# A change to a kernel

A Trainium2 kernel in Tile. Each change is traced through the code before it is run; then its result is given, and at the end why.

## The inputs

From the reference program:

~~~python
D_MODEL = 1024
BATCH = 1
SEQ = 256
DEPTH = 2
EPS = 1e-6
ROPE_THETA = 500000.0
POOL_GROUPS = 4
POOL_WINDOWS = (2, 4, 8, 16)
POOL_GROUP_DIM = D_MODEL // 8
POOL_WIDTH = POOL_GROUPS * POOL_GROUP_DIM
NSA_HEADS = D_MODEL // 128
NSA_KV_GROUPS = 2
NSA_HEAD_DIM = 64
NSA_ROT_DIM = NSA_HEAD_DIM // 4
NSA_WIDTH = NSA_HEADS * NSA_HEAD_DIM
NSA_KV_WIDTH = NSA_KV_GROUPS * NSA_HEAD_DIM
CMP_BLOCK = 32
CMP_STRIDE = 16
SEL_BLOCK = 64
SEL_TOPK = 16
WINDOW = 512
Q_BLOCK = 128
GLA_HEADS = 4
GLA_DK = D_MODEL // 16
GLA_DV = D_MODEL // 8
GLA_GATE_RANK = 16
GLA_TAU = 16.0
GLA_CHUNK = 64
GLA_WIDTH = GLA_HEADS * GLA_DV
N_BRANCHES = 3
BRANCH_WIDTH = D_MODEL // 2
D_FF = 4 * D_MODEL
PLE_DIM = 256
IN_SIZES = (POOL_WIDTH, NSA_WIDTH, 6 * NSA_KV_WIDTH, 3 * NSA_HEADS, GLA_HEADS * GLA_DK, GLA_HEADS * GLA_DK, GLA_WIDTH, GLA_GATE_RANK, GLA_WIDTH, N_BRANCHES * D_MODEL)
IN_WIDTH = sum(IN_SIZES)
kernel_name = "hybrid_pool_nsa_gla_gated_merge"
~~~

The reference program's inputs, by name, type and shape:

~~~text
x: float32 [1, 256, 1024]
p: float32 [2, 1, 256, 256]
positions: int32 [1, 256]
norm_mix: float32 [2, 1024]
w_in: float32 [2, 1024, 6440]
pool_w: float32 [2, 4, 128, 128]
pool_scale: float32 [2, 512]
cmp_pos_k: float32 [2, 32, 64]
cmp_w_k: float32 [2, 2048, 64]
cmp_pos_v: float32 [2, 32, 64]
cmp_w_v: float32 [2, 2048, 64]
gla_w_gate: float32 [2, 16, 256]
gla_b_gate: float32 [2, 256]
gla_norm: float32 [2, 128]
w_branch: float32 [2, 3, 512, 1024]
w_out: float32 [2, 1024, 1024]
norm_ffn: float32 [2, 1024]
w_ff1: float32 [2, 1024, 4096]
w_ff2: float32 [2, 4096, 1024]
norm_ple: float32 [2, 1024]
w_ple_gate: float32 [2, 1024, 1024]
w_ple_proj: float32 [2, 256, 1024]
norm_final: float32 [1024]
~~~

## The kernel

This version passes the check below. Parts that the changes do not touch are left out, as marked.

~~~python
import numpy as np
import concourse.bass as bass
import concourse.tile as tile
from concourse import mybir
F32 = mybir.dt.float32
F32R = mybir.dt.float32r
I32 = mybir.dt.int32
U32 = mybir.dt.uint32
AF = mybir.ActivationFunctionType
ALU = mybir.AluOpType
AX = mybir.AxisListType
PSUM = bass.MemoryType.PSUM
D = 1024
DEPTH = 2
EPS = 1e-6
NEG = -3.0e38
TAU_INV = 1.0 / 16.0
MAGIC = float(0x5F3759DF + 0x40000000 - 0x400000)
TWO_PI = 6.283185307179586
POOL_WINDOWS = (2, 4, 8, 16)
C_U, C_Q, C_KV, C_QK, C_V, C_AR, C_GM = 0, 512, 1024, 1816, 2328, 2840, 3368
K_ID, K_CAUS, K_GLA, K_CMP, K_SEL, K_INV, K_N = 0, 128, 256, 384, 416, 418, 426
RAW_BUFS = 3
HL_BUFS = 8
W_BUFS = 47
PREP_AHEAD = 5
LOAD_AHEAD = 4
LAST = 256
SEQ = "baqkvGuHIghi"
def _two_pi_parts():
    parts, rest = [], TWO_PI
    for lsb in (6, 15, 24):
        q = np.floor(rest * 2.0 ** lsb) / 2.0 ** lsb
        parts.append(float(q))
        rest -= q
    parts.append(float(np.float32(rest)))
    return parts
# ... lines 38 to 62 left out
    def __init__(self, src, slots=4, cols=512):
        self.src, self.slots, self.cols = src, slots, cols
        self.raw = None
        self.half = {}
class Group:
    quiet = False
    def __init__(self, unit, pairs, acc, first, last, post=None, cols=None):
        self.unit, self.pairs, self.acc, self.cols = unit, pairs, acc, cols or slice(0, unit.cols)
        self.first, self.last, self.post = first, last, post
class Columns:
    def __init__(self, unit, c, rhs, acc, first, last, post=None):
        self.unit, self.c, self.rhs, self.acc, self.first, self.last, self.post = unit, c, rhs, acc, first, last, post
class Hook:
    def __init__(self, fn):
        self.fn = fn
class Box:
    pass
def trunk(tc, x, p, positions, norm_mix, w_in, pool_w, pool_scale, cmp_pos_k, cmp_w_k, cmp_pos_v,
          cmp_w_v, gla_w_gate, gla_b_gate, gla_norm, w_branch, w_out, norm_ffn, w_ff1, w_ff2,
          norm_ple, w_ple_gate, w_ple_proj, norm_final, cst, pmat, out):
    nc = tc.nc
    mm = nc.tensor.matmul
    act = nc.scalar.activation
    tt = nc.vector.tensor_tensor
    ts = nc.vector.tensor_scalar
    stt = nc.vector.scalar_tensor_tensor
    from contextlib import ExitStack
    es = ExitStack()
    with es:
        cp = es.enter_context(tc.tile_pool(name="cp", bufs=1))
        wp = es.enter_context(tc.tile_pool(name="wp", bufs=W_BUFS))
        rp = es.enter_context(tc.tile_pool(name="rp", bufs=RAW_BUFS))
        hp = es.enter_context(tc.tile_pool(name="hp", bufs=HL_BUFS))
        gp = es.enter_context(tc.tile_pool(name="gp", bufs=1))
        sp = es.enter_context(tc.tile_pool(name="sp", bufs=2))
        pp = es.enter_context(tc.tile_pool(name="pp", bufs=8, space=PSUM))
        es.enter_context(tc.manual_schedule())
        serial = [0]
        def nm(s):
            serial[0] += 1
            return f"{s}{serial[0]}"
        def wt(dt=F32):
            return wp.tile([128, 512], dt, tag="w", name=nm("w"))
        def ps():
            return pp.tile([128, 512], F32, tag="ps", name=nm("ps"))
        def small(n, tag, bufs=2, dt=F32):
            return sp.tile([128, n], dt, tag=tag, name=nm(tag), bufs=bufs)
        load = nc.sync.dma_start
        h = [cp.tile([128, D], F32, name=f"h{t}") for t in range(2)]
        con = cp.tile([128, K_N], F32, name="con")
# ... lines 113 to 115 left out
        rst = cp.tile([128, 512], F32, name="rst")
        cols = cp.tile([128, 108], F32, name="cols")
        mixg = cp.tile([128, 16], F32, name="mixg")
        rope = cp.tile([128, 2, 2, 8], F32, name="rope")
        kbd = cp.tile([128, 32], F32, name="kbd")
        kbs = cp.tile([128, 64], F32R, name="kbs")
        final_gain = gp.tile([128, D], F32, name="final_gain")
        def gain(key, k):
            kind, i = key
            c = 8 * i + k
            return mixg[:, c:c + 1] if kind == "mix" else cols[:, {"ffn": 76, "ple": 92}[kind] + c:][:, 0:1]
        def prefetch(u):
            u.raw = rp.tile([128, u.slots, u.cols], F32, tag="raw", name=nm("raw"))
            if isinstance(u.src, list):
                for part, src in u.src:
                    load(u.raw[part], src)
            else:
                load(u.raw, u.src)
        def high(u, i):
            a, b = 2 * i, min(2 * i + 2, u.slots)
            hi = hp.tile([128, b - a, u.cols], F32R, tag="hi", name=nm("hi"))
            lo = hp.tile([128, b - a, u.cols], F32R, tag="lo", name=nm("lo"))
            act(hi, u.raw[:, a:b, :], AF.Copy)
            u.half[i] = (hi, lo)
        def low(u, i):
            a, b = 2 * i, min(2 * i + 2, u.slots)
            hi, lo = u.half[i]
            tt(lo, u.raw[:, a:b, :], hi.bitcast(F32), op=ALU.subtract)
        def newton(y, nh, tmp, engine=None, wide=False):
# ... lines 145 to 158 left out
        def square_half(s, t, c):
            junk = wt()
            act(junk, h[t][:, c * 512:(c + 1) * 512], AF.Square, scale=1.0 / 32, accum_out=s[:, c:c + 1])
            if c == 0:
                ts(s[:, 2:3], s[:, 0:1], EPS, None, op0=ALU.add)
        def rstd(s):
            ts(s[:, 3:4], s[:, 1:2], s[:, 2:3], -0.5, op0=ALU.add, op1=ALU.mult)
            newton(s[:, 4:5], s[:, 3:4], s[:, 5:6])
        def split_t(src, scale=1.0):
            q = ps()
            for k in range(4):
                nc.tensor.transpose(q[:, k * 128:(k + 1) * 128], src[:, k * 128:(k + 1) * 128], ident)
            return split(q, scale)
        def split(q, scale=1.0):
            hi, lo = wt(F32R), wt(F32R)
            act(hi, q, AF.Copy, scale=scale)
            if scale == 1.0:
                tt(lo, q, hi.bitcast(F32), op=ALU.subtract)
            else:
                stt(lo, q, scale, hi.bitcast(F32), op0=ALU.mult, op1=ALU.subtract)
            return hi, lo
        aT = {}
        rms, half_rms = {}, {}
        def turned(t, c):
            q = ps()
            for k in range(4):
                nc.tensor.transpose(q[:, k * 128:(k + 1) * 128], h[t][:, c * 512 + k * 128:c * 512 + (k + 1) * 128], ident)
            return q
        def gained(q, key, c, out):
            for part in range(2):
                for k in range(4):
                    src, g = q[:, k * 128:(k + 1) * 128], gain(key, 4 * c + k)
                    if part == 0:
                        act(out(0, k), src, AF.Copy, scale=g)
                    else:
                        stt(out(1, k), src, g, out(0, k).bitcast(F32), op0=ALU.mult, op1=ALU.subtract)
        def norm_t(t, key, cs=(0, 1), early=()):
            for c in cs:
                parts = wt(F32R), wt(F32R)
                aT.setdefault((key, t), []).append(parts)
                gained(early[0] if early else turned(t, c), key, c, lambda part, k: parts[part][:, k * 128:(k + 1) * 128])
        def norm_x(t, key, X):
            for c in range(2):
                gained(turned(t, c), key, c,
                       lambda part, k: X[4 * c + k][:, (2 * part + t) * 128:(2 * part + t + 1) * 128])
        def norm_s(t, key):
            s = small(8, "st", 6)
            for c in range(2):
                square_half(s, t, c)
            rstd(s)
            if key[0] == "ffn":
                tt(s[:, 6:7], s[:, 4:5], s[:, 4:5], op=ALU.mult)
            else:
                ts(s[:, 6:7], s[:, 4:5], 0.5, None, op0=ALU.mult)
            rms[key, t] = s[:, 4:5]
            half_rms[key, t] = s[:, 6:7]
        def lhs_of(parts, k):
            hi, lo = parts[k // 4]
            s = slice((k % 4) * 128, (k % 4) * 128 + 128)
            return hi[:, s], lo[:, s]
        sides = []
        def start(name, gen):
            sides.append([name, gen, 0])
        def pump():
            for s in sides:
                s[2] -= 1
            for s in list(sides):
                if s[2] <= 0:
                    sides.remove(s)
                    try:
                        s[2] = next(s[1]) or 1
                        sides.append(s)
                    except StopIteration:
                        pass
                    return
        def finish(name):
            for s in list(sides):
                if s[0] == name:
                    for _ in s[1]:
                        pass
                    sides.remove(s)
        items = []
        units = []
        def unit(src, slots=4, cols_=512):
            return Unit(src, slots, cols_)
        def col_unit(w, r0, c0, n):
            return unit(w[r0:r0 + 512, c0:c0 + n].rearrange("(k p) n -> p k n", p=128), 4, n)
        def rows_of(key):
            return lambda t, k: lhs_of(aT[key, t], k)
        def chunk(key, us, post, n=512, ts_=(0, 1), kts=8):
            res = []
            for t in ts_:
                box = Box()
                gs = []
                for j, u in enumerate(us):
                    pairs = [(s, (lambda t=t, k=4 * j + s: lhs_of(aT[key, t], k))) for s in range(4)]
                    gs.append(Group(u, pairs, (box, n), j == 0, j == len(us) - 1,
                                    (lambda t=t, b=box: post(t, b.ps)) if j == len(us) - 1 else None))
                res.append(gs)
            return res
        def rope_setup():
            pf = small(2, "posf", 1)
            nc.vector.tensor_copy(pf, pi_)
            inv = con[:, K_INV:K_INV + 8]
            b = [small(16, f"rp{i}", 1) for i in range(5)]
# ... lines 264 to 269 left out
            def nearest(dst, src):
                ts(dst, src, 1.0 / TWO_PI, big, op0=ALU.mult, op1=ALU.add)
                ts(dst, dst, big, None, op0=ALU.subtract)
            def less(k, part):
                stt(r, k, -part, r, op0=ALU.mult, op1=ALU.add)
# ... lines 275 to 296 left out
        def rotate(xv, t):
            tmp = wt().rearrange("p (a n c j) -> p a n c j", a=4, n=8, c=2)
            xr = xv[:, :, 0:16].rearrange("p n (c j) -> p n c j", c=2)
            for a in range(2):
                tt(tmp[:, a], xr, rope[:, t, a][:, None, None, :].to_broadcast([128, 8, 2, 8]), op=ALU.mult)
            tt(xr[:, :, 0], tmp[:, 0, :, 0], tmp[:, 1, :, 1], op=ALU.subtract)
            tt(xr[:, :, 1], tmp[:, 0, :, 1], tmp[:, 1, :, 0], op=ALU.add)
        def pool_gen(L, i):
# ... lines 305 to 311 left out
            for gpair in range(2):
                q = ps()
                for gg in range(2):
                    g = 2 * gpair + gg
                    c = slice(g * 128, (g + 1) * 128)
                    o = gg * 256
                    mm(q[:, o:o + 128], L.u[0][:, c], pmt[0][:, c], start=True, stop=True)
                    mm(q[:, o + 128:o + 256], L.u[0][:, c], pmt[1][:, c], start=True, stop=False)
                    mm(q[:, o + 128:o + 256], L.u[1][:, c], pmt[2][:, c], start=False, stop=True)
                s = wt()
                act(s, q, AF.Copy)
# ... lines 323 to 325 left out
            for t in range(2):
                q = ps()
                for g in range(4):
                    o = (g % 2) * 256 + t * 128
                    mm(q[:, g * 128:(g + 1) * 128], pw[:, g * 128:(g + 1) * 128], pooled[g // 2][:, o:o + 128],
                       start=True, stop=True)
                s = wt()
                sc = cols[:, i * 4:(i + 1) * 4][:, :, None].to_broadcast([128, 4, 128])
# ... lines 334 to 336 left out
        def att_gen(L, i):
# ... lines 338 to 343 left out
            for t in range(2):
                nc.gpsimd.memset(pbd[t], 0.0)
            kz = [(wt(F32R), wt(F32R)) for _ in range(2)]
            for g in range(2):
                for part in kz[g]:
                    nc.gpsimd.memset(part[(1 - g) * 64:(2 - g) * 64].bitcast(F32), 0.0)
            yield 2
            xs = [wt() for _ in range(2)]
            xv = [xt.rearrange("p (l v g n) -> p l v g n", l=8, v=2, g=2) for xt in xs]
            for a in range(2):
                nc.gpsimd.memset(xv[a][:, :, :, :, 15:16], 0.0)
            for kv in range(2):
                src = (L.k, L.v)[kv]
# ... lines 357 to 363 left out
                for r in range(2):
                    P = slice(64 * r, 64 * r + 64)
# ... lines 366 to 382 left out
            for g in range(2):
                G = slice(g * 64, g * 64 + 64)
# ... lines 385 to 387 left out
            q = ps()
            for l in range(16):
                mm(q[:, 0:64], wkv[l // 4][:, l % 4, :], xs[l // 8][:, (l % 8) * 64:(l % 8 + 1) * 64],
                   start=(l == 0), stop=(l == 15))
            nc.vector.tensor_copy(kbd[0:64, 0:16], q[0:64, 0:16])
            kk = small(16, "kk", 1)
            nc.vector.tensor_copy(kk[0:64], q[0:64, 16:32])
            vT = small(128, "vT", 1)
            nc.vector.tensor_copy(vT[64:128].rearrange("p (i e) -> p i e", i=4),
                                  q[64:128, 32:64][:, None, :].to_broadcast([64, 4, 32]))
            yield 1
            q = ps()
            nc.tensor.transpose(q[:, 0:64], vT[64:128, :], ident[64:128, 64:128])
            q2 = ps()
            mm(q2[64:128, 0:16], ident[0:64, 0:64], kk[0:64], start=True, stop=True)
            nc.vector.tensor_copy(kbd[64:128, 16:32], q2[64:128, 0:16])
            for part in range(2):
                dst = kbs[:, part * 32:(part + 1) * 32]
                if part == 0:
                    nc.vector.tensor_copy(dst, kbd)
                else:
                    tt(dst, kbd, kbs[:, 0:32].bitcast(F32), op=ALU.subtract)
            vbd = small(128, "vbd", 1)
            tt(vbd.rearrange("p (n d) -> p n d", n=2), q[:, 0:64][:, None, :].to_broadcast([128, 2, 64]),
               con[:, K_SEL:K_SEL + 2][:, :, None].to_broadcast([128, 2, 64]), op=ALU.mult)
            yield 2
            sums = [small(16, "sums", 2) for _ in range(2)]
            def weigh(ev, sm, th):
                ts(sm, sm, 1e-30, None, op0=ALU.max)
                nc.vector.reciprocal(sm, sm)
                stt(sm, th, 1.0, sm, op0=ALU.add, op1=ALU.mult)
                tt(ev, ev, sm[..., None].to_broadcast(list(ev.shape)), op=ALU.mult)
            ce = []
            for t in range(2):
                q = ps()
                for a in range(4):
                    A, o = slice(a * 128, (a + 1) * 128), q[:, a * 32:(a + 1) * 32]
                    mm(o, qT[t][0][:, A], kbs[:, 0:32], start=True, stop=False)
                    mm(o, qT[t][0][:, A], kbs[:, 32:64], start=False, stop=False)
                    mm(o, qT[t][1][:, A], kbs[:, 0:32], start=False, stop=True)
                e = small(128, "ce", 2)
                ev = e.rearrange("p (n c) -> p n c", n=8)
                tt(ev, q[:, 0:128].rearrange("p (n c) -> p n c", n=8),
                   con[:, K_CMP + 16 * t:K_CMP + 16 * (t + 1)][:, None, :].to_broadcast([128, 8, 16]), op=ALU.add)
                mx = small(8, "cmx", 2)
                nc.vector.tensor_reduce(mx, ev, axis=AX.X, op=ALU.max)
                ts(mx, mx, 0.5 * NEG, None, op0=ALU.max)
                tt(ev, ev, mx[:, :, None].to_broadcast([128, 8, 16]), op=ALU.subtract)
                act(e, e, AF.Exp)
                sm = small(8, "csm", 2)
                nc.vector.tensor_reduce(sm, ev, axis=AX.X, op=ALU.add)
                weigh(e.rearrange("p (i g c) -> p i g c", i=4, g=2), sm.rearrange("p (i g) -> p i g", i=4),
                      L.gate[t].rearrange("p (g i j) -> p i g j", g=2, j=3)[:, :, :, 0])
                ce.append(e)
                yield 5
            yield 1
            q = ps()
            for t in range(2):
                nc.tensor.transpose(q[:, t * 128:(t + 1) * 128], ce[t], ident)
            oT = []
            for t in range(2):
                for a in range(4):
                    nc.vector.tensor_copy(pbd[t][32 * a:32 * a + 32, a * 128:(a + 1) * 128],
                                          q[32 * a:32 * a + 32, t * 128:(t + 1) * 128])
                yield 1
            work = [(0, g, (2 * a, 2 * a + 1)) for a in range(2) for g in range(2)]
            work += [(1, g, (a,)) for a in range(4) for g in range(2)]
            st = [None] * len(work)
            def scores(n):
                t, g, hs = work[n]
                nk = 128 * (t + 1)
                q = ps()
                for a, hd in enumerate(hs):
                    o = q[:, a * 256:(a + 1) * 256].rearrange("p (b k) -> p b k", b=2) if t == 0 else q
                    A = slice(hd * 128, (hd + 1) * 128)
                    kh, kl = (k.rearrange("p (b k) -> p b k", b=2)[:, :, 0:128] if t == 0 else k for k in kz[g])
                    mm(o, qT[t][0][:, A], kh, start=True, stop=False)
                    mm(o, qT[t][0][:, A], kl, start=False, stop=False)
                    mm(o, qT[t][1][:, A], kh, start=False, stop=True)
                na = 512 // nk
                qv = q.rearrange("p (a k) -> p a k", a=na)
                dv = qv[:, :, nk - 128:nk]
                tt(dv, dv, causal[:, None, :].to_broadcast([128, na, 128]), op=ALU.add)
                mx = small(4, "mx", 4)
                nc.vector.tensor_reduce(mx[:, 0:na], qv, axis=AX.X, op=ALU.max, negate=True)
                e = wt()
                c = (g * 4 + hs[0]) * 2
                for a in range(na):
                    act(e[:, a * nk:(a + 1) * nk], q[:, a * nk:(a + 1) * nk], AF.Exp, bias=mx[:, a:a + 1],
                        accum_out=sums[t][:, c + a:c + a + 1])
                th = L.gate[t].rearrange("p (n j) -> p n j", j=3)[:, g * 4 + hs[0]:g * 4 + hs[-1] + 1, 1:3]
                weigh(e.rearrange("p (n b k) -> p n b k", n=len(hs), b=2),
                      sums[t][:, c:c + na].rearrange("p (n b) -> p n b", b=2), th)
                st[n] = e
            def turn(n):
                e = st[n]
                q = ps()
                for a in range(4):
                    nc.tensor.transpose(q[:, a * 128:(a + 1) * 128], e[:, a * 128:(a + 1) * 128], ident)
                s = wt()
                if n % 2:
                    act(s, q, AF.Copy)
                else:
                    nc.vector.tensor_copy(s, q)
                st[n] = s
            L.yB = []
            def mix(n):
                t, _, hs = work[n]
                if n in (0, 4):
                    oT.append(ps())
                    mm(oT[t], vbd, pbd[t], start=True, stop=False)
                o = oT[t][:, hs[0] * 128:(hs[-1] + 1) * 128]
                end = n + 2 == len(work) or work[n + 2][0] != t
                for br in range(2):
                    for b in range(t + 1):
                        for g in range(2):
                            G = slice(g * 64, (g + 1) * 64)
                            s = st[n + g].rearrange("p (n b k) -> p n b k", b=2, k=128)
                            rhs = s[:, :, br] if t == 0 else s[:, br, b]
                            mm(o[G].rearrange("p (n k) -> p n k", k=128) if t == 0 else o[G],
                               L.v[b][:, 256 + br * 128 + g * 64:256 + br * 128 + (g + 1) * 64], rhs,
                               start=False, stop=end and br == 1 and b == t)
                st[n] = st[n + 1] = None
                if end:
                    L.yB.append([split(oT[t], 0.5)])
            la, lb = 2, 4
            for n in range(len(work) + lb + 1):
                if n > lb and (n - lb) % 2:
                    mix(n - lb - 1)
                if la <= n < len(work) + la:
                    turn(n - la)
                if n < len(work):
                    scores(n)
                yield 3
        def gla_gen(L, i):
            wg, al = small(256, "wg", 1), small(256, "al", 1)
            nc.gpsimd.memset(wg, 0.0)
            nc.gpsimd.memset(al, 0.0)
            load(wg[0:16], gla_w_gate[i])
            gn = small(128, "gn", 1)
            load(gn, gla_norm[i].partition_broadcast(128))
            AT = []
            for t in range(2):
                a = wt()
                nc.gpsimd.memset(a, 0.0)
                AT.append(a)
            q = ps()
            for t in range(2):
                nc.tensor.transpose(q[0:16, t * 128:(t + 1) * 128], L.a[t], ident)
            nc.vector.tensor_copy(al[0:16], q[0:16, 0:256])
            yield 2
            q = ps()
            for b in range(2):
                mm(q[:, b * 256:(b + 1) * 256], wg[:, b * 128:(b + 1) * 128], al, start=True, stop=True)
            z = wt()
            for b in range(2):
                ts(z[:, b * 256:(b + 1) * 256], q[:, b * 256:(b + 1) * 256], cols[:, 8 + 2 * i + b:9 + 2 * i + b], None,
                   op0=ALU.add)
            e = wt()
            act(e, z, AF.Abs)
            act(e, e, AF.Exp, scale=-1.0)
            act(e, e, AF.Ln, bias=1.0)
            stt(z, z, 0.0, e, op0=ALU.min, op1=ALU.subtract)
            cs = wt()
            nc.vector.tensor_tensor_scan(cs, rst, z, 0.0, op0=ALU.mult, op1=ALU.add)
            yield 6
            csv = cs.rearrange("p (c n) -> p c n", n=64)
            dd = wt()
            tt(dd.rearrange("p (c n) -> p c n", n=64), csv[:, :, 63:64].to_broadcast([128, 8, 64]), csv, op=ALU.subtract)
            e1, e2 = wt(), wt()
            act(e1, cs, AF.Exp, scale=TAU_INV)
            act(e2, cs, AF.Exp, scale=-TAU_INV)
            act(dd, dd, AF.Exp, scale=TAU_INV)
            bl = small(8, "bl", 1)
            act(bl, csv[:, :, 63], AF.Exp, scale=TAU_INV)
            yield 6
            qs, kt = wt(), wt()
            k_s = [wt() for _ in range(2)]
            for par in range(2):
                nc.gpsimd.memset(k_s[par][(1 - par) * 64:(2 - par) * 64], 0.0)
            for half in range(2):
                q = ps()
                for b in range(2):
                    for t in range(2):
                        c = half * 256 + b * 128
                        nc.tensor.transpose(q[:, b * 256 + t * 128:b * 256 + (t + 1) * 128], L.qk[t][:, c:c + 128], ident)
                if half == 0:
                    stt(qs, q, 0.125, e1, op0=ALU.mult, op1=ALU.mult)
                else:
                    for par in range(2):
                        B = slice(par * 64, par * 64 + 64)
                        tt(k_s[par][B], q[B], e2[B], op=ALU.mult)
                    tt(kt, q, dd, op=ALU.mult)
                yield 2
            yield 4
            q = ps()
            for t in range(2):
                for b in range(2):
                    nc.tensor.transpose(q[:, t * 256 + b * 128:t * 256 + (b + 1) * 128],
                                        kt[:, b * 256 + t * 128:b * 256 + (t + 1) * 128], ident)
            ktt = [wt() for _ in range(2)]
            for par in range(2):
                R = slice(par * 64, par * 64 + 64)
                nc.gpsimd.memset(ktt[par][(1 - par) * 64:(2 - par) * 64], 0.0)
                nc.vector.tensor_copy(ktt[par][R], q[R])
            yield 5
            for par in range(2):
                q = ps()
                for t in range(2):
                    for b in range(2):
                        c = b * 256 + t * 128
                        o = (t * 2 + b) * 128
                        mm(q[:, o:o + 128], k_s[par][:, c:c + 128], qs[:, c:c + 128], start=True, stop=True)
                nc.vector.copy_predicated(AT[par].rearrange("p (n k) -> p n k", n=4),
                                          glam[:, None, :].to_broadcast([128, 4, 128]),
                                          q.rearrange("p (n k) -> p n k", n=4))
                yield 6
            state = [wt() for _ in range(3)]
            for c in range(3):
                nc.gpsimd.memset(state[c], 0.0)
            for c in range(3):
                t = c // 2
                q = ps()
                for b in range(2):
                    mm(q[:, b * 256:(b + 1) * 256], ktt[c % 2][:, t * 256 + b * 128:t * 256 + (b + 1) * 128],
                       L.vg[t][:, b * 256:(b + 1) * 256], start=True, stop=True)
                for hd in range(4):
                    b = hd // 2
                    B = slice((hd % 2) * 64, (hd % 2) * 64 + 64)
                    V = slice(hd * 128, (hd + 1) * 128)
                    u = q[B, V]
                    if c == 0:
                        nc.vector.tensor_copy(state[0][B, V], u)
                    else:
                        stt(state[c][B, V], state[c - 1][B, V], bl[B, b * 4 + c:b * 4 + c + 1], u,
                            op0=ALU.mult, op1=ALU.add)
                yield 1
            yield 2
            gss = small(32, "gss", 1)
            os_ = []
            for t in range(2):
                q = ps()
                for hd in range(4):
                    V = slice(hd * 128, (hd + 1) * 128)
                    b = hd // 2
                    A = AT[hd % 2][:, (t * 2 + b) * 128:(t * 2 + b + 1) * 128]
                    for c in range(2):
                        mm(q[c * 64:c * 64 + 64, V], A[:, c * 64:c * 64 + 64], L.vg[t][:, V], start=True, stop=(2 * t + c == 0))
                    for c in range(2):
                        if 2 * t + c > 0:
                            mm(q[c * 64:c * 64 + 64, V], qs[:, b * 256 + t * 128 + c * 64:b * 256 + t * 128 + c * 64 + 64],
                               state[2 * t + c - 1][:, V], start=False, stop=True)
                sq = wt()
                act(sq, q, AF.Square)
                nc.vector.tensor_reduce(gss[:, t * 4:(t + 1) * 4], sq.rearrange("p (n d) -> p n d", n=4), axis=AX.X, op=ALU.add)
                os_.append(q)
                yield 2
            g0, g1, g2, g3 = (gss[:, a * 8:(a + 1) * 8] for a in range(4))
            ts(g0, g0, 1.0 / 128, EPS, op0=ALU.mult, op1=ALU.add)
            ts(g1, g0, -0.5, None, op0=ALU.mult)
            newton(g2, g1, g3, wide=True)
            ys = []
            for t in range(2):
                wv_ = L.rw[t].rearrange("p (n d) -> p n d", n=4)
                stt(wv_, wv_, rms[("mix", i), t], gn[:, None, :].to_broadcast([128, 4, 128]), op0=ALU.mult, op1=ALU.mult)
                y = wt()
                for hd in range(4):
                    V = slice(hd * 128, (hd + 1) * 128)
                    stt(y[:, V], os_[t][:, V], g2[:, t * 4 + hd:t * 4 + hd + 1], L.rw[t][:, V], op0=ALU.mult, op1=ALU.mult)
                ys.append(y)
                yield 1
            L.yC = []
            for t in range(2):
                L.yC.append([split_t(ys[t], 0.5)])
                yield 3
        def emb_gen(L, i):
            s = wt()
            load(s.rearrange("q (t c) -> q t c", t=2), p[i, 0].rearrange("(t q) c -> q t c", q=128))
            yield 5
            q = ps()
            for t in range(2):
                for k in range(2):
                    c = slice(t * 256 + k * 128, t * 256 + (k + 1) * 128)
                    nc.tensor.transpose(q[:, c], s[:, c], ident)
            L.pT = split(q)
        def layer(i):
            L = Box()
            L.u, L.q, L.k, L.v, L.gate = [None] * 2, [None] * 2, [None] * 2, [None] * 2, [None] * 2
            L.a, L.rw, L.qk, L.vg = [None] * 2, [None] * 2, [None] * 2, [None] * 2
            L.T = {}
            L.f = {}
            kmix, kffn, kple = ("mix", i), ("ffn", i), ("ple", i)
            def hook(fn, *a):
                items.append(Hook(lambda: fn(*a)))
            def two(w, c0, n=512):
                return [col_unit(w, 0, c0, n), col_unit(w, 512, c0, n)]
            def post_q(t, q):
                s = wt()
                act(s.rearrange("p (i g d) -> p g i d", i=4, g=2), q.rearrange("p (g i d) -> p g i d", i=4, g=2), AF.Copy,
                    scale=rms[kmix, t])
                L.q[t] = s
            def post_kv1(t, q):
                L.k[t], L.v[t] = wt(), wt()
                for dst, c, e in ((L.k[t], 0, act), (L.v[t], 128, None)):
                    o4 = dst[:, 0:256].rearrange("p (g u d) -> p g u d", g=2, u=2)
                    i4 = q[:, c:c + 128].rearrange("p (g d) -> p g d", g=2)[:, :, None, :].to_broadcast([128, 2, 2, 64])
                    if e is act:
                        act(o4, i4, AF.Copy, scale=rms[kmix, t])
                        act(dst[:, 256:384], q[:, c + 256:c + 384], AF.Copy, scale=rms[kmix, t])
                    else:
                        ts(o4, i4, rms[kmix, t], None, op0=ALU.mult)
                        ts(dst[:, 256:384], q[:, c + 256:c + 384], rms[kmix, t], None, op0=ALU.mult)
            def post_kv2(t, q):
                act(L.k[t][:, 384:512], q[:, 0:128], AF.Copy, scale=rms[kmix, t])
                ts(L.v[t][:, 384:512], q[:, 128:256], rms[kmix, t], None, op0=ALU.mult)
                finish("rope")
                L.gate[t] = small(24, "gate", 2)
                act(L.gate[t], q[:, 256:280], AF.Tanh, scale=half_rms[kmix, t])
                rotate(L.q[t].rearrange("p (n d) -> p n d", n=8), t)
                rotate(L.k[t].rearrange("p (n d) -> p n d", n=8), t)
                if t == 1:
                    start("att", att_gen(L, i))
            def post_u(t, q):
                L.u[t] = wt()
                act(L.u[t], q, AF.Copy, scale=rms[kmix, t])
                if t == 1:
                    start("pool", pool_gen(L, i))
            got = set()
            def ready(c, t):
                got.add((c, t))
                if len(got) == 8:
                    start("gla", gla_gen(L, i))
            def post_ar1(t, q):
                L.a[t] = small(16, "a", 2)
                ts(L.a[t], q[:, 0:16], rms[kmix, t], None, op0=ALU.mult)
                L.rw[t] = L.rw[t] or wt()
                act(L.rw[t][:, 0:248], q[:, 16:264], AF.Tanh, scale=half_rms[kmix, t])
                stt(L.rw[t][:, 0:248], L.rw[t][:, 0:248], 1.0, q[:, 16:264], op0=ALU.add, op1=ALU.mult)
                ready("a", t)
            def post_ar2(t, q):
                L.rw[t] = L.rw[t] or wt()
                act(L.rw[t][:, 248:512], q[:, 0:264], AF.Tanh, scale=half_rms[kmix, t])
                stt(L.rw[t][:, 248:512], L.rw[t][:, 248:512], 1.0, q[:, 0:264], op0=ALU.add, op1=ALU.mult)
                ready("b", t)
            def post_qk(t, q):
                L.qk[t] = wt()
                ts(L.qk[t], q, rms[kmix, t], None, op0=ALU.mult)
                ready("q", t)
            def post_v(t, q):
                L.vg[t] = wt()
                act(L.vg[t], q, AF.Copy, scale=rms[kmix, t])
                ready("v", t)
            def post_gm(br, n):
                def f(t, q):
                    L.T[br, t, n] = wt()
                    act(L.T[br, t, n], q, AF.Tanh, scale=half_rms[kmix, t])
                return f
            wi = w_in[i]
            cq = chunk(kmix, two(wi, C_Q), post_q)
            ck = chunk(kmix, two(wi, C_KV), post_kv1)
            if i == 0:
                hook(norm_t, 0, kmix, (0,))
                early = []
                hook(lambda: early.append(turned(0, 1)))
                first = cq[0][0]
                items.append(Group(first.unit, first.pairs[:3], first.acc, True, False))
                items[-1].quiet = True
                hook(norm_t, 1, kmix, (0,))
                hook(norm_t, 0, kmix, (1,), early)
                items.append(Group(first.unit, first.pairs[3:], first.acc, False, False))
                items.append(cq[1][0])
                hook(lambda: need(units[1], 1))
                hook(norm_t, 1, kmix, (1,))
                hook(norm_s, 0, kmix)
                items.append(cq[0][1])
                hook(lambda: need(units[3], 1))
                hook(norm_s, 1, kmix)
                items.append(cq[1][1])
                items.extend(ck[0])
                cq[1] = []
            else:
                items.append(cq[0][0])
                hook(norm_s, 0, kmix)
                items.extend([cq[0][1], ck[0][0]])
                hook(norm_t, 1, kmix)
                items.append(ck[0][1])
                items.append(cq[1].pop(0))
                hook(norm_s, 1, kmix)
            hook(lambda: start("emb", emb_gen(L, i)))
            if i == 0:
                hook(lambda: late_start())
            items.extend(cq[1] + ck[1])
            feeds = {"k": (C_KV + 512, 280, post_kv2), "u": (C_U, 512, post_u), "a": (C_AR, 264, post_ar1),
                     "b": (C_AR + 264, 264, post_ar2), "q": (C_QK, 512, post_qk), "v": (C_V, 512, post_v)}
            def feed(c):
                c0, n, post = feeds[c]
                for gs in chunk(kmix, two(wi, c0, n), post, n):
                    items.extend(gs)
            def gm(br, ns=(0, 1)):
                for n in ns:
                    for gs in chunk(kmix, two(wi, C_GM + br * D + n * 512), post_gm(br, n)):
                        items.extend(gs)
            def branch(br, name, attr, first, ns=(0, 1)):
                for n in ns:
                    if br == 1:
                        wr = w_branch[i, br][:, n * 512:(n + 1) * 512].rearrange("(g i d) n -> g d i n", g=2, i=4)
                        u = unit([(slice(g * 64, g * 64 + 64), wr[g]) for g in range(2)])
                    else:
                        u = col_unit(w_branch[i, br], 0, n * 512, 512)
                    for t in range(2):
                        box = Box()
                        def post(t=t, n=n, box=box):
                            T = L.T[br, t, n]
                            stt(T, T, 1.0, box.ps, op0=ALU.add, op1=ALU.mult)
                            if first:
                                L.T["m", t, n] = T
                            else:
                                m = L.T["m", t, n]
                                tt(m, m, T, op=ALU.add)
                        pairs = [(s, (lambda t=t, s=s: lhs_of(getattr(L, attr)[t], s))) for s in range(4)]
                        items.append(Group(u, pairs, (box, 512), True, True, post))
            for c in SEQ:
                if c in feeds:
                    feed(c)
                elif c in "GHI":
                    gm("GHI".index(c))
                elif c == "g":
                    hook(finish, "pool")
                    branch(0, "pool", "yA", True)
                elif c == "h":
                    hook(finish, "att")
# ... lines 819 to 824 left out
            def merge_t(n, t):
                L.mT[t, n] = split_t(L.T["m", t, n], 0.5)
            wu = {(kh, n): col_unit(w_out[i], kh * 512, n * 512, 512) for kh in range(2) for n in range(2)}
            wbox = {(t, n): Box() for t in range(2) for n in range(2)}
            def out_group(kh, t, n):
                pairs = [(s, (lambda s=s: (L.mT[t, kh][0][:, s * 128:(s + 1) * 128],
                                           L.mT[t, kh][1][:, s * 128:(s + 1) * 128]))) for s in range(4)]
                def post():
                    hv = h[t][:, n * 512:(n + 1) * 512]
                    tt(hv, wbox[t, n].ps, hv, op=ALU.add)
                items.append(Group(wu[kh, n], pairs, (wbox[t, n], 512), kh == 0, kh == 1, post if kh == 1 else None))
# ... lines 836 to 851 left out
            X = []
# ... lines 853 to 855 left out
            for t in range(2):
                for n in range(2):
# ... lines 858 to 861 left out
                    def post(t=t, n=n, box=box):
                        L.pw[t, n] = wt()
                        act(L.pw[t, n], box.ps, AF.Copy, scale=0.5)
                    items.append(Group(pu, pairs, (box, 512), True, True))
                    evac.append(post)
                    items[-1].quiet = t * 2 + n <= 1
# ... lines 868 to 875 left out
                    def post(c=c, box=box):
                        q = box.ps
                        if c % 2 == 0:
                            L.z = wt()
                        z, zc = L.z, L.z[:, c % 2 * 256:c % 2 * 256 + 256]
                        act(zc, q[:, 256:512], AF.Copy)
                        tt(zc, zc, q[:, 0:256], op=ALU.add)
                        if c % 2:
                            stt(z, z, 0.0, z, op0=ALU.max, op1=ALU.mult)
                            L.f[j, c // 2] = split(z)
# ... lines 886 to 888 left out
            def ff2_group(j, t, n, u):
                def lhs(s):
                    o = s % 2 * 256 + t * 128
                    hi, lo = L.f[j, s // 2]
                    return hi[:, o:o + 128], lo[:, o:o + 128]
                def post():
                    hv = h[t][:, n * 512:(n + 1) * 512]
                    stt(hv, ybox[t, n].ps, half_rms[kffn, t], hv, op0=ALU.mult, op1=ALU.add)
                items.append(Group(u, [(s, (lambda s=s: lhs(s))) for s in range(4)], (ybox[t, n], 512), j == 0, j == 7,
                                   post if j == 7 else None))
# ... lines 899 to 913 left out
            def post_g(n):
                def f(t, q):
                    s = wt()
                    act(s, q, AF.Tanh, scale=half_rms[kple, t])
                    stt(s, s, 1.0, L.pw[t, n], op0=ALU.add, op1=ALU.mult)
                    hv = h[t][:, n * 512:(n + 1) * 512]
                    tt(hv, hv, s, op=ALU.add)
                return f
            def post_last(t, c0, n, box):
                s = wt()[:, 0:n]
                cc = slice(c0, c0 + n)
                act(s, box.ps, AF.Tanh, scale=half_rms[kple, t])
                if t == 1 and c0 + n == D:
# ... lines 927 to 939 left out
                if t == 0:
                    nc.gpsimd.tensor_tensor(y, hv, gain, op=ALU.mult)
                elif c0 + n < D:
                    tt(y, hv, gain, op=ALU.mult)
# ... lines 944 to 952 left out
                if t == 0:
                    g = nc.gpsimd
                    newton(r, nh, tmp, g)
                    g.tensor_scalar(fin[0][1], fin[0][1], r, None, op0=ALU.mult)
# ... lines 957 to 969 left out
            else:
                gg = [[None, None], [None, None]]
                for t in range(2):
                    for n in range(2):
                        gg[n][t] = []
                        parts = [(0, 512)] if (t, n) != (1, 1) else [(0, LAST), (LAST, 512 - LAST)]
                        for o, w in parts:
                            box = Box()
                            for j, u in enumerate(gu[n]):
                                pairs = [(s, (lambda t=t, k=4 * j + s: lhs_of(aT[kple, t], k))) for s in range(4)]
                                post = (lambda t=t, c=n * 512 + o, w=w, b=box: post_last(t, c, w, b)) if j else None
                                gg[n][t].append(Group(u, pairs, (box, w), j == 0, j == 1, post, slice(o, o + w)))
            items.append(gg[0][0][0])
            hook(norm_s, 0, kple)
# ... lines 984 to 1008 left out
        def raw_free():
            if loaded < RAW_BUFS:
                return True
            u = units[loaded - RAW_BUFS]
            return n_lo > where[id(u), u.slots // 2 - 1]
        def fetch(n):
            nonlocal loaded
            while loaded < min(len(units), n + LOAD_AHEAD + 1) and raw_free():
                prefetch(units[loaded])
                loaded += 1
        def next_low():
            nonlocal n_lo
            if n_lo < n_hi:
                low(*halves[n_lo])
                n_lo += 1
        def next_high(n):
            nonlocal n_hi, live
            if n_hi < len(halves) and live < HL_BUFS:
                u = halves[n_hi][0]
                if place[id(u)] < loaded and place[id(u)] <= n + PREP_AHEAD:
                    high(*halves[n_hi])
                    n_hi += 1
                    live += 1
        def step(n):
            next_low()
            next_high(n)
            fetch(n)
        def need(u, i):
            while n_lo <= where[id(u), i]:
                fetch(place[id(u)])
                next_high(place[id(u)])
                next_low()
# ... lines 1041 to 1043 left out
        u0.raw = rp.tile([128, 4, 512], F32, tag="raw", name=nm("raw"))
        u1 = units[1]
        u1.raw = rp.tile([128, 4, 512], F32, tag="raw", name=nm("raw"))
        def rows_in(t, c):
            load(h[t][:, c * 512:(c + 1) * 512], x[0, t * 128:(t + 1) * 128, c * 512:(c + 1) * 512])
        def half_in(u, c):
            load(u.raw[:, 2 * c:2 * c + 2, :], u.src[:, 2 * c:2 * c + 2, :])
# ... lines 1051 to 1072 left out
        nc.tensor.transpose(q[:, 0:16], mixr[0:16, 0:128], ident[0:16, 0:16])
        nc.vector.tensor_copy(mixg, q[:, 0:16])
        nc.gpsimd.memset(kbd, 0.0)
        nc.gpsimd.memset(rst, 1.0)
        nc.gpsimd.memset(rst.rearrange("p (c n) -> p c n", n=64)[:, :, 0:1], 0.0)
        next_high(0)
        next_low()
        def late_start():
            q = ps()
            nc.tensor.transpose(q[:, 0:108], rows[0:108, 0:128], ident[0:108, 0:108])
            nc.vector.tensor_copy(cols, q[:, 0:108])
            start("rope", rope_setup())
        at = -1
        for it in items:
# ... lines 1087 to 1094 left out
            if isinstance(it, Columns):
                cc = slice(it.c * 128, (it.c + 1) * 128)
                for s in range(4):
                    need(it.unit, s // 2)
# ... lines 1099 to 1101 left out
                    if s == 0:
                        mm(box.ps, wh, x, start=it.first, stop=False)
                    mm(box.ps[:, 0:256], wl, x[:, 0:256], start=False, stop=False)
                    if s > 0:
                        mm(box.ps, wh, x, start=False, stop=(it.last and s == 3))
                step(at)
                pump()
            else:
                last = len(it.pairs) - 1
                for j, (slot, lhs) in enumerate(it.pairs):
# ... lines 1112 to 1114 left out
                    ah, al = lhs()
                    mm(box.ps, ah, wh, start=(it.first and j == 0), stop=False)
                    mm(box.ps, ah, wl, start=False, stop=False)
                    mm(box.ps, al, wh, start=False, stop=(it.last and j == last))
                    if j % 2 == 1:
                        if not it.quiet:
# ... lines 1121 to 1127 left out
_INS = ["x", "p", "positions", "norm_mix", "w_in", "pool_w", "pool_scale", "cmp_pos_k", "cmp_w_k", "cmp_pos_v",
        "cmp_w_v", "gla_w_gate", "gla_b_gate", "gla_norm", "w_branch", "w_out", "norm_ffn", "w_ff1", "w_ff2",
        "norm_ple", "w_ple_gate", "w_ple_proj", "norm_final"]
def kernel(**inputs):
# ... lines 1132 to 1137 left out
    args = [nc.dram_tensor(n, a.shape, mybir.dt.from_np(a.dtype), kind="ExternalInput").ap() for n, a in arrays.items()]
    res = nc.dram_tensor("out_h", (1, 256, D), F32, kind="ExternalOutput").ap()
# ... lines 1140 to 1144 left out
~~~

## The check

Each version is built for the chip and then run in the instruction-level simulator with its race detector on. The run must end, and the outputs must be finite and agree with the reference within bounds. A version can fail by a data race, a semaphore race, a deadlock, NaN or inf, wrong values, a read of memory that it has not written, or a refusal by the build. The simulator fills memory that was never written with NaN and refuses most reads of bytes that still belong to an earlier tile. Tile gives a tile its slot at its first write; tiles of one tag take their slots in the order in which the code first writes them, while other ready work may be reordered; a deadlock over slots is found when the kernel is built.

## Change 1, to the kernel above

~~~diff
--- before.py
+++ after.py
@@ -585,11 +585,8 @@
                 for b in range(2):
                     nc.tensor.transpose(q[:, t * 256 + b * 128:t * 256 + (b + 1) * 128],
                                         kt[:, b * 256 + t * 128:b * 256 + (t + 1) * 128], ident)
-            ktt = [wt() for _ in range(2)]
-            for par in range(2):
-                R = slice(par * 64, par * 64 + 64)
-                nc.gpsimd.memset(ktt[par][(1 - par) * 64:(2 - par) * 64], 0.0)
-                nc.vector.tensor_copy(ktt[par][R], q[R])
+            ktt = wt()
+            nc.vector.tensor_copy(ktt, q)
             yield 5
             for par in range(2):
                 q = ps()
@@ -605,17 +602,20 @@
             state = [wt() for _ in range(3)]
             for c in range(3):
                 nc.gpsimd.memset(state[c], 0.0)
+            q = [ps(), ps()]
             for c in range(3):
-                t = c // 2
-                q = ps()
-                for b in range(2):
-                    mm(q[:, b * 256:(b + 1) * 256], ktt[c % 2][:, t * 256 + b * 128:t * 256 + (b + 1) * 128],
-                       L.vg[t][:, b * 256:(b + 1) * 256], start=True, stop=True)
+                t, R = c // 2, slice((c % 2) * 64, (c % 2) * 64 + 64)
+                for hd in range(4):
+                    o = c % 2 * 256 + hd // 2 * 128
+                    mm(q[c // 2][(hd % 2) * 64:(hd % 2) * 64 + 64, o:o + 128],
+                       ktt[R, t * 256 + hd * 64:t * 256 + (hd + 1) * 64], L.vg[t][R, hd * 128:(hd + 1) * 128],
+                       start=True, stop=True)
+            for c in range(3):
                 for hd in range(4):
                     b = hd // 2
                     B = slice((hd % 2) * 64, (hd % 2) * 64 + 64)
                     V = slice(hd * 128, (hd + 1) * 128)
-                    u = q[B, V]
+                    u = q[c // 2][B, c % 2 * 256 + b * 128:c % 2 * 256 + b * 128 + 128]
                     if c == 0:
                         nc.vector.tensor_copy(state[0][B, V], u)
                     else:
~~~

### Trace

1. The diff, hunk by hunk.
- Hunk 1: two half-zeroed `ktt[par]` tiles become one `ktt = wt()` (tag "w", [128, 512] fp32), filled by `tensor_copy(ktt, q)` over all 128 partitions. Two GpSimd memsets and one "w" tile go.
- Hunk 2a: the per-chunk `q = ps()` becomes `q = [ps(), ps()]` (tag "ps", one 2 KiB bank each). The two K=128, M=128, N=256 matmuls per chunk become four K=64, M=64, N=128 matmuls, with operands `ktt[R, ...]` and `L.vg[t][R, ...]`. All twelve are traced before any reader.
- Hunk 2b: a second `for c in range(3)` holds the state updates, and `u` is read at a new index.

2. Is every byte of `ktt` written before it is read? The four transposes write `q[:, t * 256 + b * 128:t * 256 + (b + 1) * 128]`, columns 0, 128, 256 and 384, 128 wide, on all partitions. The whole bank is written, so `tensor_copy(ktt, q)` copies no unwritten PSUM. The copy has one PSUM input on VectorE and an fp32 SBUF output, which is legal. The removed memsets covered only the zeroed halves, and the new matmuls no longer depend on those zeros because `R` selects the rows directly. The waits that go with the memsets were those of the matmuls on GpSimd. The wait on the VectorE copy stays, through Tile's tracking of `ktt`.

3. Layout of `ktt`. `kt[:, b*256 + t*128 ...]` has feature `b*128 + p` on partitions and tokens of tile t on columns. After the transpose, partitions are tokens of tile t and column `t*256 + b*128 + f` is feature `b*128 + f`. With GLA_DK = 64, head hd owns columns `t*256 + hd*64` to `+64`. The new slice `ktt[R, t * 256 + hd * 64:t * 256 + (hd + 1) * 64]` is exactly that. Chunk c = 2t + par is partitions `par*64` to `par*64+64`, and `R` uses `c % 2`.

4. Do the values match the old form? The old read `q[B, V]` had rows `(hd % 2)*64` of block b = hd // 2 and columns `hd*128` to `+128`, that is, head hd's keys against head hd's values, summed over the non-zero token half. The new matmul contracts `ktt[R, head hd]` with `L.vg[t][R, hd * 128:(hd + 1) * 128]` over the same 64 tokens. The sum is the same, with the zero terms dropped.

5. The twelve matmuls by hand (operand rows, output tile, output partitions, output columns):
- c=0, rows 0-63, `q[0]`: hd0 partitions 0-63, columns 0-127; hd1 64-127, 0-127; hd2 0-63, 128-255; hd3 64-127, 128-255.
- c=1, rows 64-127, `q[0]`: hd0 0-63, 256-383; hd1 64-127, 256-383; hd2 0-63, 384-511; hd3 64-127, 384-511.
- c=2, t=1, rows 0-63, `q[1]`: hd0 0-63, 0-127; hd1 64-127, 0-127; hd2 0-63, 128-255; hd3 64-127, 128-255.

The reader takes `q[c // 2][B, c % 2 * 256 + b * 128 ...]`. For c=0, hd=3 this is `q[0][64:128, 128:256]`; for c=1, hd=2 it is `q[0][0:64, 384:512]`; for c=2, hd=1 it is `q[1][64:128, 0:128]`. Each matches its writer. Columns 256-511 of `q[1]` are neither written nor read.

6. Are the operands legal? The stationary and moving operands both start at partition 0 or both at 64, and the outputs start at 0 or 64. These are allowed tile positions, and row and column follow from the start partitions. Each output is 128 fp32 columns inside one bank. The build has no ground here to refuse.

7. Written-bits. Every matmul has `start=True, stop=True`. Each clears the bits of its bank on the quadrants it writes and overwrites its own columns. Only bits are cleared and earlier data stays, and no matmul in this loop accumulates, so no sum is lost this way.

8. Do two row tiles write one bank at once? From step 5, c=0 runs in the row tile at partition 0 and c=1 in the row tile at partition 64, and both write `q[0]`, a single bank. All eight are 64x64 tiles of one tiling mode.
- c=0 hd3 writes quadrants 2-3 of the bank and c=0 hd2 writes quadrants 0-1. The next instruction on TensorE, c=1 hd0, writes quadrants 0-1 from the other row tile, and c=1 hd1 writes quadrants 2-3. So c=0 hd2 and c=1 hd0 share bank and quadrants, as do c=0 hd3 and c=1 hd1.
- The Trainium skill, "PSUM — Partial Sum Buffer", states that different row tiles may not access one bank at the same time, that software must synchronise them, and that two such writes into one bank and quadrant raise the collision error. It also states that disjoint columns in one bank and quadrant do not prevent a collision.
- The Trainium skill, "TensorE: Matmul & The Clock Gate", states that matmuls start and end in program order but that those in different row groups run concurrently, a few nanoseconds apart. Program order therefore does not separate the writes in time.

9. Does any line order c=1 behind the completion of c=0? The eight matmuls on `q[0]` are traced back to back, with no `yield` and no reader between them, since the VectorE reads moved to the second loop. Their regions are disjoint, so there is no data dependency. Tile gives two TensorE instructions on one bank queue order only. The inputs `ktt` and `L.vg[0]` are the same tiles for c=0 and c=1, so nothing delays c=1 once c=0 has started. In the old form every matmul used all 128 rows and each chunk had its own `ps()`. Nothing closes the conflict.

10. The boundary c=1 to c=2 changes row tile from 64 back to 0, but it also changes bank from `q[0]` to `q[1]`. Two live tiles never share a bank, so that pair is clean. Inside one chunk the row tile is fixed, and hd0 and hd1 are different column tiles on disjoint partitions, which is allowed.

11. PSUM slots. Two tiles are taken in place of three, in write order `q[0]` then `q[1]`, and both are released by the second loop, whose `yield 1` steps remain. `q[1]` lives two pump steps longer than before, out of 8 slots. Its readers need only `state` and `bl`, both written earlier. The driver lines that allocate group accumulators are left out, so the full count of live slots cannot be formed. A slot deadlock is possible but is not shown by the printed lines. SBUF use falls by one "w" tile.

12. Weighing. Indices, values, initialisation and operand legality all close. The fault that the printed lines establish is the bank conflict in `q[0]` between the row-0 matmuls of c=0 and the row-64 matmuls of c=1. It is present on every schedule, and it is first met in layer 0 of `gla_gen`. A slot deadlock at build would come earlier but is only possible. The forecast is a PSUM bank conflict reported as a data race.

Verdict before the run: it fails with a data race (chance of passing: 9 in 100).

### Result

The version failed with a data race.

~~~text
PsumBankConflict: PSUM bank conflict (core 0): PE WRITE(ps350_1719) and the earlier PE WRITE(ps350_1719) both use PSUM bank 2, partitions 0-31, and nothing orders them: the earlier instruction is PE instruction #790 and engine PE is only synchronized with PE instructions through #732. PSUM collision: two Tensor Engine matmuls from different row tiles (stationary operands at SBUF partitions 0 and 64, tiling mode 64x64) write the same PSUM bank quadrant (partitions 0-63 and 0-63) without ordering. The PE array runs different row tiles of one tiling mode concurrently; on trn2 this is NRT error 1004 (PSUM_COLLISION) at 4 or more fp32 columns per matmul and silently wrong sums at 1-2 columns.
Prior Instruction I-1723 :  PE Matmult out=[dt.float32@ps350_1719_set+128:[[512, 64], [1, 128]]] in=[dt.float32@w161_849_set+256:[[512, 64], [1, 128]], dt.float32@w270_1369_set+128:[[512, 64], [1, 64]]] start_tensor_calc=True stop_tensor_calc=True tile_size=(64, 64) tile_position=(0, 0) 
Current Instruction I-1725 :  PE Matmult out=[dt.float32@ps350_1719_set+256:[[512, 64], [1, 128]]] in=[dt.float32@w161_849_set+32768:[[512, 64], [1, 128]], dt.float32@w270_1369_set+32768:[[512, 64], [1, 64]]] start_tensor_calc=True stop_tensor_calc=True tile_size=(64, 64) tile_position=(64, 0) 
~~~

## Trying a fix

Step 8 found it: I-1723 is c=0 hd2 (`ps350_1719_set+128`, tile_position (0, 0)) and I-1725 is c=1 hd0 (`+256`, (64, 0)). A repair can give each row tile its own bank; indexing the two tiles by `c % 2` needs no third tile.

~~~diff
--- before.py
+++ after.py
@@ -607,6 +607,6 @@
                 t, R = c // 2, slice((c % 2) * 64, (c % 2) * 64 + 64)
                 for hd in range(4):
-                    o = c % 2 * 256 + hd // 2 * 128
-                    mm(q[c // 2][(hd % 2) * 64:(hd % 2) * 64 + 64, o:o + 128],
+                    o = c // 2 * 256 + hd // 2 * 128
+                    mm(q[c % 2][(hd % 2) * 64:(hd % 2) * 64 + 64, o:o + 128],
                        ktt[R, t * 256 + hd * 64:t * 256 + (hd + 1) * 64], L.vg[t][R, hd * 128:(hd + 1) * 128],
                        start=True, stop=True)
@@ -616,5 +616,5 @@
                     B = slice((hd % 2) * 64, (hd % 2) * 64 + 64)
                     V = slice(hd * 128, (hd + 1) * 128)
-                    u = q[c // 2][B, c % 2 * 256 + b * 128:c % 2 * 256 + b * 128 + 128]
+                    u = q[c % 2][B, c // 2 * 256 + b * 128:c // 2 * 256 + b * 128 + 128]
                     if c == 0:
                         nc.vector.tensor_copy(state[0][B, V], u)
~~~

`q[0]` now holds c=0 in columns 0-255 and c=2 in 256-511, both from rows 0-63; `q[1]` holds only c=1, from rows 64-127. No bank sees two row tiles, and writer and reader use one index. `q[0]` now lives until the last update, so both slots are held through the pump steps. A slot deadlock or a hidden later fault stays possible, but the count is still two tiles, so passing is likely. Chance of passing: 88 in 100.

The patched version passed the check.

The run confirms the cure, though not on a chip: `q[0]` takes only operand rows 0-63 and `q[1]` only rows 64-127, so the matmuls need no wait between row tiles. Nothing of the change is given up. "both slots are held through the pump steps" is too wide: the last read of `q[1]` is the c=1 update, before the second `yield 1`; only `q[0]` is held until the c=2 update.

## Why change 1 failed

The rule is in the message and in the Trainium skill, "PSUM — Partial Sum Buffer": two row tiles of one tiling mode must not write one bank and quadrant unsynchronised. Before the change, the matmuls used all 128 rows of a half-zeroed `ktt[par]`, with one `ps()` per chunk. A chip would be harmed too (not run): that page reports error 1004 at 4 or more fp32 columns per matmul, and these write 128.

The trace in hindsight. The forecast was right. Steps 8 and 9 decided it, and both hold: one gave the pair that was reported, the other the missing order. The second pair of step 8, c=0 hd3 against c=1 hd1, was not reported; the patched version puts it in different banks too. Step 11 left a slot deadlock open because the driver lines are left out. The failing version was built and ran as far as the conflict, and the patched version passed with `q = [ps(), ps()]` kept, so that doubt is closed.

To carry over. When a change slices matmul operands to part of the partitions and packs several outputs into one PSUM tile, list the operand start partition, bank and quadrants of each matmul. Matmuls from different row tiles of one tiling mode that would write one bank and quadrant need separate PSUM tiles, or a wait or an explicit drain between them; disjoint columns in one bank and quadrant do not suffice.
